# A change to a kernel

A Trainium2 kernel in Tile. Each change is traced through the code before it is run; then its result is given, and at the end why.

## The inputs

From the reference program:

~~~python
D_MODEL = 1024
BATCH = 1
SEQ = 1024
DEPTH = 1
RWKV_HEAD_DIM = 64
RWKV_DIM = D_MODEL // 2
RWKV_HEADS = RWKV_DIM // RWKV_HEAD_DIM
DECAY_LORA = 64
AAA_LORA = 64
GN_EPS = 64e-5
NSA_HEAD_DIM = 64
NSA_DIM = D_MODEL // 2
NSA_Q_HEADS = NSA_DIM // NSA_HEAD_DIM
NSA_KV_GROUPS = 2
NSA_GROUP_SIZE = NSA_Q_HEADS // NSA_KV_GROUPS
NSA_KV_DIM = NSA_KV_GROUPS * NSA_HEAD_DIM
CMP_BLOCK = 32
CMP_STRIDE = 16
CMP_HIDDEN = 256
SEL_BLOCK = 64
N_SELECT = 16
WINDOW = 512
Q_BLOCK = 128
ROPE_THETA = 500000.0
ROPE_DIM = NSA_HEAD_DIM // 4
MEM_LEN = 256
X_HEADS = 4
X_HEAD_DIM = D_MODEL // X_HEADS
D_FF = 2816
CONV_WIDTH = 3
LN_EPS = 1e-5
ALPHA = (2 * DEPTH) ** 0.25
BETA = (8 * DEPTH) ** -0.25
NEG = -1e30
BIG = 1e30
RWKV_COLS = 3 * RWKV_DIM + DECAY_LORA + AAA_LORA
NSA_COLS = NSA_DIM + 6 * NSA_KV_DIM + 3 * NSA_Q_HEADS
GATE_COLS = 2 * D_MODEL
N_IN = RWKV_COLS + NSA_COLS + GATE_COLS
kernel_name = 'hybrid_rwkv7_nsa_deepnorm_layer'
_first_inputs = setup_inputs
~~~

The reference program's inputs, by name, type and shape:

~~~text
x: float32 [1, 1024, 1024]
mem: float32 [1, 256, 1024]
w_in: float32 [1, 1024, 5016]
rwkv_mu: float32 [1, 1664]
rwkv_w0: float32 [1, 512]
rwkv_w2: float32 [1, 64, 512]
rwkv_a0: float32 [1, 512]
rwkv_a2: float32 [1, 64, 512]
rwkv_k_k: float32 [1, 512]
rwkv_k_a: float32 [1, 512]
rwkv_r_k: float32 [1, 8, 64]
rwkv_gn_g: float32 [1, 512]
rwkv_gn_b: float32 [1, 512]
nsa_pe_k: float32 [1, 32, 64]
nsa_pe_v: float32 [1, 32, 64]
nsa_ck_w1: float32 [1, 2048, 256]
nsa_ck_w2: float32 [1, 256, 64]
nsa_cv_w1: float32 [1, 2048, 256]
nsa_cv_w2: float32 [1, 256, 64]
merge_p_a: float32 [1, 512, 1024]
merge_p_b: float32 [1, 512, 1024]
mix_w_o: float32 [1, 1024, 1024]
ln1_g: float32 [1, 1024]
ln1_b: float32 [1, 1024]
xa_wq: float32 [1, 1024, 1024]
xa_wk: float32 [1, 1024, 1024]
xa_wv: float32 [1, 1024, 1024]
xa_wo: float32 [1, 1024, 1024]
ln2_g: float32 [1, 1024]
ln2_b: float32 [1, 1024]
ffn_w_up: float32 [1, 1024, 5632]
ffn_conv_w: float32 [1, 3, 5632]
ffn_conv_b: float32 [1, 5632]
ffn_w_down: float32 [1, 2816, 1024]
ln3_g: float32 [1, 1024]
ln3_b: float32 [1, 1024]
~~~

## The kernel

This version passes the check below. Parts that the changes do not touch are left out, as marked.

~~~python
import math
from contextlib import ExitStack
import numpy as np
import concourse.bass as bass
import concourse.tile as tile
from concourse import mybir
from concourse._compat import with_exitstack
F32 = mybir.dt.float32
F32R = mybir.dt.float32r
AF = mybir.ActivationFunctionType
OP = mybir.AluOpType
AX = mybir.AxisListType
PSUM = bass.MemoryType.PSUM
DRAM = bass.MemoryType.DRAM
P = 128
D = 1024
T = 1024
NT = T // P
HALF = 512
RC = 512
NSA0 = 3 * RC + 128
NSA_COLS = 512 + 6 * 128 + 24
GATE0 = NSA0 + NSA_COLS
FF = 2816
NF = FF // P
CH = 64
NC8 = HALF // CH
MEM = 256
ALPHA = 2.0 ** 0.25
LN_EPS = 1e-5
GN_EPS = 64e-5
DEC = math.exp(-0.5)
NEG = -1e30
X_SCALE = 256.0 ** -0.5
WUNIT = 1024
BRANCHES = (1, 2, 0)
AHEAD = 3
PB = 4
PSPLIT = "ggv"
FILL = (1, 0.9, 0.95, 0.95, 0.95, 0.95, 0.95, 0.95)
FILL0 = 0
PLAN = "mmmmmmmm" "aaaa" "a" "aaaammmm" "mmmmaaaa" "aaaa" "aa" "mmmmaama" "mmaa" "a" "maaammmm" + "aaaam" * 5
LAG = 3
GT = 8
XQ = 3
LC, LS = (2, 2)
GATES1 = (1, 1, 1, 1, 1, 1, 2, 4)
C_ONES = 0
C_GM = 128
C_M16 = 256
C_SCAN = 320
C_COS = C_SCAN + HALF
C_SIN = C_COS + P
C_CAU = C_SIN + P
C_TAIL = C_CAU + P
C_CMP = C_TAIL + P
C_CAUT = C_CMP + T
C_TAILT = C_CAUT + P
C_ANY = C_TAILT + P
C_HOT = C_ANY + 1
C_ID = C_HOT + 3
C_N = C_ID + P
# ... lines 63 to 81 left out
    half = 8
# ... lines 83 to 90 left out
def bc(ap, n):
    return ap[:, None, :].to_broadcast([ap.shape[0], n, ap.shape[1]])
class Act:
    def __init__(self, new, name, nk=8):
        self.h, self.l = [], []
        for a in range(2):
            self.h.append([new([P, 4, HALF], F32R, f"{name}h{a}{b}") for b in range(nk // 4)])
            self.l.append([new([P, 4, HALF], F32R, f"{name}l{a}{b}") for b in range(nk // 4)])
    def mov(self, k, half):
        return self.h[half][k // 4][:, k % 4, :], self.l[half][k // 4][:, k % 4, :]
    def sta(self, k, tt):
        half, q = divmod(tt, 4)
        s = slice(q * P, q * P + P)
        return self.h[half][k // 4][:, k % 4, s], self.l[half][k // 4][:, k % 4, s]
@with_exitstack
def layer_kernel(ctx: ExitStack, tc, I, out, cst):
    nc = tc.nc
    const = ctx.enter_context(tc.tile_pool(name="const", bufs=1))
    sm = ctx.enter_context(tc.tile_pool(name="sm", bufs=4))
    drp = ctx.enter_context(tc.tile_pool(name="drp", bufs=1, space=DRAM))
    cur = {}
    turn = {}
    def opened(name, side="left"):
        st = ExitStack()
        ctx.callback(st.close)
        return st, st.enter_context(tc.tile_pool(name=name, bufs=1, side=side, reuse_waits="tile"))
    def banks(name, **roles):
        if "psum" in cur:
            cur["psum"][0].close()
        st = ExitStack()
        ctx.callback(st.close)
        cur["psum"] = st, st.enter_context(tc.tile_pool(name=name, bufs=1, space=PSUM, reuse_waits="tile"))
        cur["banks"] = roles
    def stt(shape, dt=F32, name="st"):
        return cur["st"].tile(shape, dt, tag="st", name=name, bufs=cur["nst"])
    def b8(shape, dt=F32, name="b8"):
        if "plan" in cur:
            p, n = cur[next(cur["plan"])]
            return p.tile(shape, dt, tag="a8", name=name, bufs=n)
        return cur["b8"].tile(shape, dt, tag="a8", name=name, bufs=cur["n8"])
    def in_turn(key, xs):
        turn[key] = turn.get(key, -1) + 1
        return xs[turn[key] % len(xs)]
    def bank(role, name):
        b = in_turn(role, cur["banks"][role])
        return cur["psum"][1].tile([P, HALF], F32, tag=f"b{b}", name=name, bufs=1)
    def pg(name="pg"):
        return bank("g", name)
    def pss(name="pss"):
        return bank("s", name)
    def pst(name="pst"):
        return bank("t", name)
    def pso(name="pso"):
        return bank("o", name)
    V, S, G, PE, SP = nc.vector, nc.scalar, nc.gpsimd, nc.tensor, nc.sync
    ident = const.tile([P, P], F32, name="ident")
    SP.dma_start(ident, cst[:, C_ID:C_ID + P])
    _, wa = opened("wa", "right")
# ... lines 149 to 152 left out
    epsln = const.tile([P, 1], F32, name="epsln")
    V.memset(epsln, LN_EPS)
    epsgn = const.tile([P, 1], F32, name="epsgn")
    V.memset(epsgn, GN_EPS)
    def mm3(o, lh, ll, rh, rl, start, stop):
        PE.matmul(o, lh, rh, start=start, stop=False)
        PE.matmul(o, lh, rl, start=False, stop=False)
        PE.matmul(o, ll, rh, start=False, stop=stop)
    def split(src, h, l):
        S.activation(h, src, AF.Copy)
        V.tensor_sub(l, src, h.bitcast(F32))
    class W:
        def __init__(self, ku):
            self.ku, self.h, self.l = ku, [], []
        def at(self, k, c, m):
            u, q = divmod(k, self.ku)
            return self.h[u][:, q, c:c + m], self.l[u][:, q, c:c + m]
    def wload(pieces, kt=8):
        n = sum(p.shape[1] for p in pieces)
        w = W(min(kt, WUNIT // n))
        for k0 in range(0, kt, w.ku):
            ku = min(w.ku, kt - k0)
            wp = in_turn("w", cur["w"])
            raw = wp.tile([P, ku, n], F32, tag="raw", bufs=1, name="raw")
            h = wp.tile([P, ku, n], F32R, tag="wh", bufs=2, name="wh")
            l = wp.tile([P, ku, n], F32R, tag="wl", bufs=2, name="wl")
            o = 0
            for p in pieces:
                m = p.shape[1]
                SP.dma_start(raw[:, :, o:o + m], p[k0 * P:(k0 + ku) * P].rearrange("(k p) n -> p k n", p=P))
                o += m
            split(raw, h, l)
            w.h.append(h)
            w.l.append(l)
        return w
    def gemmT(o, w, cc, act, half, m=P, nk=8):
        for k in range(nk):
            mm3(o, *w.at(k, cc, m), *act.mov(k, half), k == 0, k == nk - 1)
    def gemmN(o, act, tt, w, cc, n, nk=8):
        for k in range(nk):
            mm3(o, *act.sta(k, tt), *w.at(k, cc, n), k == 0, k == nk - 1)
    def to_T(src, tt, act):
        half, q = divmod(tt, 4)
        for kh in range(2):
            pt = pst("toT").rearrange("p (k t) -> p k t", t=P)
            for k in range(4):
                PE.transpose(pt[:, k, :], src[:, (kh * 4 + k) * P:(kh * 4 + k + 1) * P], ident)
            sl = slice(q * P, q * P + P)
            split(pt, act.h[half][kh][:, :, sl], act.l[half][kh][:, :, sl])
    win = I["w_in"][0]
    x = I["x"][0]
    xT = Act(lambda sh, dt, n: xp.tile(sh, dt, name=n), "xT")
    xts = []
    def x_load(n):
        for _ in range(n):
            tt = len(xts)
            xt = p0.tile([P, D], F32, tag="xt", name="xt", bufs=6)
            SP.dma_start(xt, x[tt * P:(tt + 1) * P, :])
            xts.append(xt)
# ... lines 212 to 214 left out
    NV = 13 + 28 + 44 + 132 + 32
    pv = const.tile([P, NV], F32, name="pv")
# ... lines 217 to 222 left out
    for gi, grp in enumerate(groups):
        n = sum(r for _, r in grp)
        rows = p0.tile([P, P], F32, name=f"rows{gi}")
# ... lines 226 to 240 left out
    def pc(name, i):
        return pv[:, col[name] + i:col[name] + i + 1]
    ya = drp.tile([RC, T], F32, name="ya")
    yb = drp.tile([512, T], F32, name="yb")
    gscr = drp.tile([2048, T], F32, name="gscr")
    rawn = drp.tile([T, NSA_COLS], F32, name="rawn")
    cso = p0.tile([P, 2 * P], F32, name="cso")
    SP.dma_start(cso, cst[:, C_COS:C_CAU])
    def nsa_proj(cc, n, scale, nh, w=None, ahead=lambda tt: None):
        w = w or wload([win[:, NSA0 + cc:NSA0 + cc + n]])
        for tt in range(NT):
# ... lines 252 to 259 left out
            a = p0.tile([P, nh, 16], F32, name="rpa", tag="rpa", bufs=2)
            b = p0.tile([P, nh, 16], F32, name="rpb", tag="rpb", bufs=2)
# ... lines 262 to 266 left out
    rows_h = [slice(0, 64), slice(64, 128)]
    KHc = [const.tile([P, 64], F32R, name=f"KHc{g}") for g in range(2)]
    KLc = const.tile([67, 2, 64], F32R, name="KLc")
    VC = const.tile([P, 2, 130], F32R, name="VC")
# ... lines 271 to 274 left out
    def windows(cc, pe):
        blk = b8([P, 16, 2, 63], name="blk")
        for g in range(2):
            ev = p0.tile([P, 4, 2, 64], F32, name="ev", tag="ev", bufs=2)
# ... lines 279 to 291 left out
    def compress(bh, bl, w1, w2, is_k):
        ps = pg("cm")
# ... lines 294 to 299 left out
        w2s = sm.tile([P, 2, 64], F32, name="w2s", tag="w2s", bufs=1)
        SP.dma_start(w2s, I[w2][0].rearrange("(j p) d -> p j d", p=P))
        ps = pst("hT").rearrange("p (j i) -> p j i", i=256)
# ... lines 303 to 322 left out
    kscr = drp.tile([D, MEM], F32, name="kscr")
    vscr = drp.tile([MEM, D], F32, name="vscr")
    memh = p0.tile([P, 8, MEM], F32R, name="memh")
    meml = p0.tile([P, 8, MEM], F32R, name="meml")
    def mem_T():
        for mt in range(2):
            m = p0.tile([P, D], F32, tag="xt", name="mem", bufs=6)
            SP.dma_start(m, I["mem"][0][mt * P:(mt + 1) * P, :])
            for kh in range(2):
                pt = pst("mT").rearrange("p (k t) -> p k t", t=P)
                for k in range(4):
                    PE.transpose(pt[:, k, :], m[:, (kh * 4 + k) * P:(kh * 4 + k + 1) * P], ident)
                ms = slice(mt * P, mt * P + P)
                split(pt, memh[:, kh * 4:kh * 4 + 4, ms], meml[:, kh * 4:kh * 4 + 4, ms])
    def mem_k(j):
        w = wload([I["xa_wk"][0][:, j * 256:(j + 1) * 256]])
        for q in range(2):
            ps = pg("mk")
            for k in range(8):
                mm3(ps[:, :MEM], *w.at(k, q * P, P), memh[:, k], meml[:, k], k == 0, k == 7)
            t = stt([P, MEM], name="mks")
            S.activation(t, ps[:, :MEM], AF.Copy)
            SP.dma_start(kscr[j * 256 + q * P:j * 256 + q * P + P, :], t)
    def mem_v(j):
        w = wload([I["xa_wv"][0][:, j * 256:(j + 1) * 256]])
        for mt in range(2):
            ms = slice(mt * P, mt * P + P)
            ps = pg("mv")
            for k in range(8):
                mm3(ps[:, :256], memh[:, k, ms], meml[:, k, ms], *w.at(k, 0, 256), k == 0, k == 7)
            t = stt([P, 256], name="mvs")
            S.activation(t, ps[:, :256], AF.Copy)
            SP.dma_start(vscr[ms, j * 256:(j + 1) * 256], t)
# ... lines 356 to 360 left out
    om = const.tile([P, 17], F32, name="om")
# ... lines 362 to 365 left out
    hbias = const.tile([P, 8], F32, name="hbias")
# ... lines 367 to 386 left out
    def gate_parts():
        while gq:
            j = gq.pop(0)
            w = wload([win[:, GATE0 + j * P:GATE0 + (j + 1) * P]])
            for half in range(2):
# ... lines 392 to 396 left out
                t = cur["st"].tile([P, HALF], F32, tag="gst", name="gst", bufs=1)
# ... lines 398 to 400 left out
    gates = gate_parts()
    def gate_chunk(n=16):
        for _ in range(n):
            next(gates, None)
    scope0.close()
    r_scope, rp = opened("rp")
    cur.update(st=rp, w=[wa])
    banks("ps1", g=[0, 1], s=[2, 3, 6], b=[4], c=[5], o=[7])
    csr = rp.tile([P, C_COS], F32, name="csr")
    SP.dma_start(csr, cst[:, 0:C_COS])
    ones = csr[:, C_ONES:C_ONES + P]
    gmask = csr[:, C_GM:C_GM + P]
    lw = rp.tile([P, RC], F32, name="lw")
    SP.dma_start(lw[0:64, :], I["rwkv_w2"][0])
    SP.dma_start(lw[64:128, :], I["rwkv_a2"][0])
    def e2(name):
        return rp.tile([P, HALF], F32, tag="e", name=name, bufs=9)
    def ex(name):
        return rp.tile([P, HALF], F32, tag="ex", name=name, bufs=6)
    def et(name):
        return rp.tile([P, HALF], F32, tag="et", name=name, bufs=2)
    def ey(name):
        return rp.tile([P, HALF], F32, tag="ey", name=name, bufs=2)
    def ew(name):
        return rp.tile([P, HALF], F32, tag="ew", name=name, bufs=2)
    def ec(name):
        return rp.tile([P, HALF], F32, tag="ec", name=name, bufs=2)
    def k4(name, dt=F32):
        return rp.tile([P, NC8, 2, CH], dt, tag="k4", name=name, bufs=8)
    def k8(name):
        return rp.tile([P, NC8, 2, 2, CH], F32, tag="k8", name=name, bufs=2)
    def kd(name):
        return rp.tile([P, NC8, 2, CH], F32, tag="kd", name=name, bufs=2)
    LO = rp.tile([P, T], F32, name="LO")
    def shifted(ps, dst, idx, half, last):
        S.activation(dst, ps, AF.Identity, scale=om[:, idx:idx + 1])
        V.scalar_tensor_tensor(dst[:, 1:HALF], ps[:, 0:HALF - 1], pc("rwkv_mu", idx), dst[:, 1:HALF], op0=OP.mult, op1=OP.add)
        if half == 0:
            V.tensor_copy(last, ps[:, HALF - 1:HALF])
        else:
            V.scalar_tensor_tensor(dst[:, 0:1], last, pc("rwkv_mu", idx), dst[:, 0:1], op0=OP.mult, op1=OP.add)
    def project(w, cc, idx, dsts):
        last = sm.tile([P, 1], F32, name="last", tag="last", bufs=4)
        for half in range(2):
            ps = pg("prj")
            gemmT(ps, w, cc, xT, half)
            shifted(ps, dsts[half], idx, half, last)
    def inv_norm(sq, bank_, tile_, scale, eps):
        ps = bank_("vs")
        for b in range(4):
            PE.matmul(ps[:, 2 * b:2 * b + 2], sq[:, b * P:(b + 1) * P], ones[:, 0:P:64], start=True, stop=True)
        rs = sm.tile([P, 8], F32, name="rs", tag="rs", bufs=2)
        if eps is None:
            V.tensor_scalar(rs, ps[:, 0:8], scale, 1e-24, op0=OP.mult, op1=OP.max)
            S.activation(rs, rs, AF.Sqrt)
        else:
            S.activation(rs, ps[:, 0:8], AF.Sqrt, scale=scale, bias=eps)
        V.reciprocal(rs, rs)
        w = tile_("w")
        S.activation(w.rearrange("p (a d) -> p a d", d=64), rs[:, :, None].to_broadcast([P, 8, 64]), AF.Copy)
        ps = bank_("bc")
        for b in range(4):
            PE.transpose(ps[:, b * P:(b + 1) * P], w[:, b * P:(b + 1) * P], ident)
        return ps
    zvs = {}
    def rwkv_half(hp, half, X):
        Xr, Xk, Xv = X
        AG, CU, ET, E2, E3 = (e2(n) for n in ("AG", "CU", "ET", "E2", "E3"))
        lo = LO[:, half * HALF:(half + 1) * HALF]
        cs_ = slice(hp * P, hp * P + P)
        ps = pss("pw")
# ... lines 472 to 474 left out
        S.activation(E3, ps, AF.Tanh, scale=0.5, bias=hbias[:, hp:hp + 1])
        G.tensor_scalar(E3, E3, 0.5, 0.5, op0=OP.mult, op1=OP.add)
        S.activation(AG, ps2, AF.Tanh, scale=0.5, bias=hbias[:, 4 + hp:5 + hp])
        G.tensor_scalar(AG, AG, 0.5, 0.5, op0=OP.mult, op1=OP.add)
        r8 = lambda a: a.rearrange("p (c t) -> p c t", t=CH)
        V.tensor_tensor_scan(CU, csr[:, C_SCAN:C_SCAN + HALF], E3, 0.0, op0=OP.mult, op1=OP.add)
        S.activation(ET, CU, AF.Exp, scale=-DEC)
        S.activation(E2, CU, AF.Exp, scale=DEC)
        G.tensor_tensor(E3, CU, E3, op=OP.subtract)
        S.activation(E3, E3, AF.Exp, scale=-DEC)
        TMP, KKN = e2("TMP"), e2("KKN")
        S.activation(TMP, Xk, AF.Square, scale=pc("rwkv_k_k", hp))
        ps = inv_norm(TMP, pss, ew, 64.0, None)
        V.scalar_tensor_tensor(KKN, Xk, pc("rwkv_k_k", hp), ps, op0=OP.mult, op1=OP.mult)
        KP, BH, KH = e2("KP"), e2("BH"), e2("KH")
        S.activation(KP, AG, AF.Identity, scale=pc("rwkv_k_a", hp), bias=om[:, 13 + hp:14 + hp])
        G.tensor_tensor(KP, KP, Xk, op=OP.mult)
        V.tensor_tensor(BH, KKN, AG, op=OP.mult)
        V.tensor_tensor(BH, BH, E2, op=OP.mult)
        V.tensor_tensor(KH, KP, E2, op=OP.mult)
        WC = sm.tile([P, NC8, 1], F32, name="WC", tag="WC", bufs=3)
        G.tensor_copy(WC, r8(ET)[:, :, CH - 1:CH])
        BB, KB_ = e2("BB"), e2("KB")
        wc = r8(ET)[:, :, CH - 1:CH].to_broadcast([P, NC8, CH])
        G.tensor_tensor(r8(BB), r8(BH), wc, op=OP.mult)
        G.tensor_tensor(r8(KB_), r8(KH), wc, op=OP.mult)
        TMP, BV = e2("TMP2"), ec("BV")
        V.scalar_tensor_tensor(TMP, Xr, pc("rwkv_r_k", hp), KP, op0=OP.mult, op1=OP.mult)
        ps = pss("pbo")
        PE.matmul(ps, ones, TMP, start=True, stop=True)
        V.scalar_tensor_tensor(BV, ps, 64.0, Xv, op0=OP.mult, op1=OP.mult)
        AMR = k8("AMR")
        for h, rw in enumerate(rows_h):
            V.scalar_tensor_tensor(AMR[rw, :, 0, h, :], r8(KKN[rw]), -1.0, r8(E3[rw]), op0=OP.mult, op1=OP.mult)
            V.tensor_tensor(AMR[rw, :, 1, h, :], r8(Xr[rw]), r8(ET[rw]), op=OP.mult)
        GB, KS, SV, ZV = k4("GB"), k4("KS"), k4("SV"), k4("ZV")
        zvs[hp, half] = ZV
        if half == 0:
            for h, rw in enumerate(rows_h):
                G.memset(ZV[rw, 0, h, :], 0.0)
        for j in range(2):
            ps = pss("gb").rearrange("p (c a t) -> p c a t", a=2, t=CH)
            for ci in range(4):
                c = 4 * j + ci
# ... lines 519 to 526 left out
            for h in range(2):
                rx = rows_h[1 - h]
                m = gmask[rx].rearrange("p (a t) -> p a t", a=2)[:, None].to_broadcast([64, 4, 2, CH])
                V.tensor_tensor(AMR[rx, 4 * j:4 * j + 4, :, h, :], ps[rx], m, op=OP.mult)
        for src, flip, dsts in ((BB, 0, (KS,)), (KB_, 1, (KS,)), (Xv, 1, (ZV, SV))):
            ps = pss("tr").rearrange("p (c n) -> p c n", n=P)
            for c in range(4):
                PE.transpose(ps[:, c, :], src[:, c * P:(c + 1) * P], ident)
            if src is Xv:
                mv = sm.tile([P, 4, 2], F32, name="vm", tag="vm", bufs=2)
                V.tensor_reduce(mv, ps.rearrange("p c (h d) -> p c h d", h=2), axis=AX.X, op=OP.add)
            for q, rq in enumerate(rows_h):
                for h in range(2):
                    ro = rows_h[1 - h] if flip else rows_h[h]
                    for dst in dsts:
                        o, i = dst[ro, q:NC8:2, h, :], ps[rq, :, h * 64:h * 64 + 64]
                        if src is Xv:
                            m = mv[rq, :, h][:, :, None].to_broadcast([64, 4, 64])
                            V.scalar_tensor_tensor(o, m, -1.0 / 64, i, op0=OP.mult, op1=OP.add)
                        else:
                            S.activation(o, i, AF.Copy)
        LT = GB[:, :, 0, :]
        d1 = drp.tile([8, NC8, 16, 16], F32, name="d1", tag="d1", bufs=2)
        d2 = drp.tile([2, 8, NC8, 16, 16], F32, name="d2", tag="d2", bufs=2)
# ... lines 551 to 554 left out
        LB = rp.tile([64, 16, 16], F32, name="LB", tag="LB", bufs=1)
        SP.dma_start(LB, d1.rearrange("a c s t -> (a c) s t"))
        DB = rp.tile([64, 2, 16, 16], F32, name="DB", tag="DB", bufs=1)
        G.memset(DB[:, 0], 0.0)
        G.memset(DB[:, 0].rearrange("p a b -> p (a b)")[:, 0:256:17], 1.0)
        tmp = rp.tile([64, 240], F32, name="stmp", tag="stmp", bufs=1)
# ... lines 561 to 566 left out
        UU, DD, EE = r8(et("UU")), r8(et("DD")), kd("EE")
        QQ = UU
        G.memset(DD, 0.0)
        G.memset(EE, 0.0)
        for hb in range(8):
            r0 = (hb // 4) * 64 + (hb % 4) * 16
            cc = (hb % 4) * 16
            for w in range(2):
                SP.dma_start((DD, EE[:, :, hb // 4, :])[w][r0:r0 + 16, :, cc:cc + 16], d2[w, hb].rearrange("c s t -> s c t"))
        G.tensor_tensor(UU, LT, bc(csr[:, C_M16:C_M16 + 64], NC8), op=OP.mult)
        yield
        ps = bank("b", "q1").rearrange("p (c d) -> p c d", d=CH)
        for c in range(NC8):
            for rw in rows_h:
                PE.matmul(ps[rw, c, :], UU[rw, c], DD[rw, c], start=True, stop=True)
        S.activation(QQ, ps, AF.Copy)
        ps = bank("b", "d1").rearrange("p (c d) -> p c d", d=CH)
        for c in range(NC8):
            for h in range(2):
                a = slice(h * 64, h * 64 + 32)
                PE.matmul(ps[a, c, 0:32], EE[a, c, h, 0:32], QQ[a, c, 0:32], start=True, stop=True)
        for h in range(2):
            a = slice(h * 64, h * 64 + 32)
            V.tensor_tensor(DD[a, :, 0:32], DD[a, :, 0:32], ps[a, :, 0:32], op=OP.add)
        ps = bank("b", "e1").rearrange("p (c d) -> p c d", d=CH)
        for c in range(NC8):
            for h, rw in enumerate(rows_h):
                PE.matmul(ps[rw, c, :], QQ[rw, c], EE[rw, c, h], start=True, stop=True)
        for h, rw in enumerate(rows_h):
            V.tensor_tensor(EE[rw, :, h], EE[rw, :, h], ps[rw], op=OP.add)
        ps = bank("b", "q2").rearrange("p (c d) -> p c d", d=CH)
        for c in range(NC8):
            for h in range(2):
                a, b = slice(h * 64, h * 64 + 32), slice(h * 64 + 32, h * 64 + 64)
                PE.matmul(ps[b, c, 0:32], LT[a, c, 32:64], DD[a, c, 0:32], start=True, stop=True)
        for h in range(2):
            b = slice(h * 64 + 32, h * 64 + 64)
            S.activation(QQ[b, :, 0:32], ps[b, :, 0:32], AF.Copy)
        ps = bank("b", "e2").rearrange("p (c d) -> p c d", d=CH)
        for c in range(NC8):
            for h in range(2):
                a, b = slice(h * 64, h * 64 + 32), slice(h * 64 + 32, h * 64 + 64)
                PE.matmul(ps[a, c, 0:32], QQ[b, c, 0:32], EE[b, c, h, 32:64], start=True, stop=True)
        for h in range(2):
            a = slice(h * 64, h * 64 + 32)
            V.tensor_copy(EE[a, :, h, 32:64], ps[a, :, 0:32])
        yield
        nxt = zvs.get((hp, half + 1))
        pair = lambda t: t.rearrange("p h d -> p (h d)")
        for c in range(NC8):
            ps = bank("c", "x")
            PE.matmul(ps[:, 0:P], pair(AMR[:, c, 0]), pair(ZV[:, c]), start=True, stop=True)
            XS = sm.tile([P, P], F32, name="XS", tag="XS", bufs=2)
            V.tensor_copy(XS, ps[:, 0:P])
            ps = bank("c", "sa")
            PE.matmul(ps[:, 0:P], pair(EE[:, c]), XS, start=True, stop=True)
            V.tensor_copy(SV[0:64, c, 0, :], ps[0:64, 0:64])
            S.activation(SV[64:128, c, 1, :], ps[64:128, 64:128], AF.Copy)
            if not (half == 1 and c == NC8 - 1):
                ps = bank("c", "z")
                PE.matmul(ps[:, 0:P], pair(KS[:, c]), pair(SV[:, c]), start=True, stop=True)
                for h, rw in enumerate(rows_h):
                    dst = ZV[rw, c + 1, h, :] if c < NC8 - 1 else nxt[rw, 0, h, :]
                    V.scalar_tensor_tensor(dst, ZV[rw, c, h, :], WC[rw, c, :], ps[rw, h * 64:h * 64 + 64], op0=OP.mult, op1=OP.add)
        psy = pso("psy")
        for c in range(NC8):
# ... lines 633 to 637 left out
        Y = ey("Y")
        S.activation(Y, psy, AF.Copy)
        Y2 = ey("Y2")
        S.activation(Y2, Y, AF.Square)
        ps = inv_norm(Y2, pso, ew, 1.0, epsgn)
        V.tensor_tensor(Y, Y, ps, op=OP.mult)
        S.activation(Y, Y, AF.Identity, scale=pc("rwkv_gn_g", hp), bias=pc("rwkv_gn_b", hp))
        G.tensor_tensor(Y, Y, BV, op=OP.add)
        SP.dma_start(ya[hp * P:(hp + 1) * P, half * HALF:(half + 1) * HALF], Y)
    def wc_(a, n=P):
        return win[:, a:a + n]
    def piece(a):
        return wload([wc_(a)]), 0
    project(*piece(3 * RC), 12, [LO[:, 0:HALF], LO[:, HALF:T]])
    S.activation(LO[0:64, :], LO[0:64, :], AF.Tanh)
    Xs, its = {}, {}
    def pre(i):
        hp, half = divmod(i, 2)
        if half == 0:
            Xs[hp] = [[ex(f"X{a}{j}") for j in range(3)] for a in range(2)]
            for j in range(3):
                project(*piece(j * RC + hp * P), j * 4 + hp, [Xs[hp][a][j] for a in range(2)])
        its[i] = rwkv_half(hp, half, Xs[hp][half])
        next(its[i])
    pre(0)
    pre(1)
    next(its[0])
    for i in range(8):
        with tc.high_priority(offset=100000):
            next(its[i], None)
            if i < 7:
                next(its[i + 1])
        if i < 6:
            pre(i + 2)
        for _ in range(GATES1[i]):
            gate_chunk()
# ... lines 674 to 677 left out
    mkr = npl.tile([P, C_ANY - C_CAU], F32R, name="mkr")
    idr = npl.tile([P, P], F32R, name="idr")
    V.tensor_copy(idr, ident)
    flags = npl.tile([P, 4], F32, name="flags")
# ... lines 682 to 685 left out
    KL = npl.tile([67, 2, 2, T], F32R, name="KL")
    for br, cc in enumerate((768, 1024)):
        kl_ = b8([P, NT, P], name="kld")
        G.dma_start(kl_, rawn[:, cc:cc + P].rearrange("(a p) c -> p a c", p=P))
        KHt = npl.tile([P, 2, T], F32R, name=f"KHt{br}")
# ... lines 691 to 703 left out
        VV = npl.tile([P, NT, 2, 129], F32R, name=f"VV{br}")
# ... lines 705 to 712 left out
    def queries(qb):
        qr = stt([P, 4, 2, 64], name="qr")
        src = rawn[qb * P:(qb + 1) * P, 0:512].rearrange("t (g r d) -> g t r d", g=2, r=4)
        for g in range(2):
            SP.dma_start(qr[:, :, g, :], src[g])
        gr = sm.tile([P, 8, 3], F32, name="gr", tag="gr", bufs=3)
        SP.dma_start(gr, rawn[qb * P:(qb + 1) * P, 1280:1304].rearrange("t (h c) -> t h c", c=3))
        S.activation(gr, gr, AF.Exp, scale=-1.0)
        V.tensor_scalar(gr, gr, 1.0, None, op0=OP.add)
# ... lines 722 to 724 left out
        ps = pst("qT").rearrange("p (r t) -> p r t", t=P)
        for r in range(4):
            PE.transpose(ps[:, r, :], qr[:, r].rearrange("p g d -> p (g d)"), ident)
        Q = npl.tile([P, 8, P], F32R, tag="q", bufs=2, name="Q")
        Q2 = b8([67, 2, 4, P], F32R, name="Q2")
        for g, rw in enumerate(rows_h):
# ... lines 731 to 735 left out
    def span(qb, br):
        lo = max(0, qb - 4) if br == 2 else 0
        return lo, 1 if br == 0 else qb + 1 - lo
    nms = [npl.tile([P, 4, 67], F32R, name=f"nm{i}") for i in range(2)]
    for t_ in nms:
        V.memset(t_.bitcast(F32), 0.0)
    def maxima(qb, g, Q, Q2):
        pad = in_turn("nm", nms)
        nm = pad[:, :, 64:67]
        for br in (1, 2, 0):
# ... lines 746 to 749 left out
            if nk > HALF:
                part = sm.tile([P, 2, 4], F32, name="part", tag="part", bufs=3)
# ... lines 752 to 777 left out
        ps = pst("row")
# ... lines 779 to 782 left out
    def weights(qb, g, br, kb, Q, Q2):
# ... lines 784 to 797 left out
        hl = npl.tile([P, 4, P], F32R, tag="ph", bufs=PB, name="ph")
        h = hl[:kw]
        l = npl.tile([P, 4, P], F32R, tag="pl", bufs=PB, name="pl") if br else hl[64:128]
        e = npl.tile([P, 4, P], F32, tag="pe", bufs=3, name="pe")[:kw]
# ... lines 802 to 808 left out
    LTURN = [G.tensor_tensor if c == "g" else V.tensor_tensor for c in PSPLIT]
    def values(qb, g, br, kb, h, l, po, gr, O):
# ... lines 811 to 813 left out
        due = [f for n, f in late if n <= 0]
# ... lines 815 to 826 left out
        t = npl.tile([65, HALF], F32, name="po1", tag="po1", bufs=2)
# ... lines 828 to 830 left out
    def combined(qb, g, br, t, gr, O):
        ps = pst("poT")[:, 0:260].rearrange("p (r n) -> p r n", n=65)
        for r in range(4):
            PE.transpose(ps[:, r, :], t[:, r * P:(r + 1) * P], ident[0:65, 0:65])
        rs = sm.tile([P, 4], F32, name="prs", tag="prs", bufs=4)
# ... lines 836 to 838 left out
        first = br == BRANCHES[0]
        o = d if first else npl.tile([P, 4, 64], F32, name="po2", tag="po2", bufs=2)
# ... lines 841 to 845 left out
    def stored(qb, O):
        ps = pst("oT")
        for k in range(4):
            PE.transpose(ps[:, k * P:(k + 1) * P], O[:, 2 * k:2 * k + 2, :].rearrange("p h d -> p (h d)"), ident)
        t = stt([P, 4, P], name="o1")
        S.activation(t, ps.rearrange("p (k t) -> p k t", t=P), AF.Copy)
        cur["upper"] = qb <= 4
        S.dma_start(yb[:, qb * P:(qb + 1) * P].rearrange("(k p) t -> p k t", p=P), t)
    macc = []
    def y_load(src, half, y, new):
        for k in range(4):
            t = new([P, HALF], name="yld")
            SP.dma_start(t, src[k * P:(k + 1) * P, half * HALF:(half + 1) * HALF])
            split(t, y.h[half][0][:, k], y.l[half][0][:, k])
    def y_act(yp):
        return Act(lambda sh, dt, n: yp.tile(sh, dt, tag=n, bufs=1, name=n), "y", nk=4)
    def gate_load(i, k, half, new):
        gt = new([P, HALF], name="gl")
        (S if i else SP).dma_start(gt, gscr[i * D + k * P:i * D + (k + 1) * P, half * HALF:(half + 1) * HALF])
        return gt
    def fillers():
# ... lines 867 to 870 left out
        ml = lambda sh, name: npl.tile(sh, F32, tag="ml", bufs=2, name=name)
        y = y_act(yp)
        macc.extend([yp.tile([P, 4, HALF], F32, name=f"macc{a}{b}") for b in range(2)] for a in range(2))
        for half in range(2):
# ... lines 875 to 914 left out
    def fill(n):
        owed[0] += n
        while owed[0] >= 1:
            next(more, None)
            owed[0] -= 1
    qs = {NT - 1: queries(NT - 1)}
    outs = {}
    def blocks(qb, g):
        if g == 0:
            outs[qb] = npl.tile([P, 8, 64], F32, tag="O", bufs=2, name="O")
        Q, Q2, gr = qs[qb]
        for br in BRANCHES:
            po = pso("po")
            for kb in range(span(qb, br)[1]):
                pend.append((qb, g, br, kb, *weights(qb, g, br, kb, Q, Q2), po, gr, outs[qb]))
                if len(pend) > AHEAD:
                    values(*pend.pop(0))
                yield
    pend = []
    items = [(qb, g) for qb in reversed(range(NT)) for g in range(2)]
    for _ in maxima(NT - 1, 0, *qs[NT - 1][:2]):
# ... lines 936 to 940 left out
        gen = iter(()) if nq is None else maxima(nq, ng, *qs[nq][:2])
        nb = sum(span(qb, br)[1] for br in BRANCHES)
        did = 0
        for z, _ in enumerate(blocks(qb, g)):
# ... lines 945 to 948 left out
        for _ in gen:
# ... lines 950 to 955 left out
    ml = lambda sh, name: npl.tile(sh, F32, tag="ph", bufs=PB, name=name)
# ... lines 957 to 967 left out
    _, mp = opened("mp")
    _, wb = opened("wb")
    _, sp = opened("sp")
# ... lines 971 to 976 left out
    def merged(half, k, m):
        mh, ml = mT.h[half][k // 4][:, k % 4, :], mT.l[half][k // 4][:, k % 4, :]
        S.activation(mh, m, AF.Copy, scale=0.5)
        V.scalar_tensor_tensor(ml, m, 0.5, mh.bitcast(F32), op0=OP.mult, op1=OP.subtract)
# ... lines 981 to 984 left out
        ps = pg("mg")
        gemmT(ps, w[j], (k % 2) * P, y, 0, nk=4)
        V.scalar_tensor_tensor(g, g, 1.0, ps, op0=OP.add, op1=OP.mult)
# ... lines 988 to 990 left out
    _, ap_ = opened("ap")
    cur["a"] = ap_, 9
    def layer_norm(acc, gname, bname, dst):
# ... lines 994 to 996 left out
        def rows(tt):
            r = acc[tt // 2][:, tt % 2, :]
            bs = sm.tile([P, 2, 6], F32, name="bs", tag="bs", bufs=2)
            mv = sm.tile([P, 3], F32, name="mv", tag="mv", bufs=2)
# ... lines 1001 to 1013 left out
        return rows
    def residual(src, order):
        acc = [b8([P, 2, D], name="acc") for _ in range(4)]
        for i in order:
            SP.dma_start(acc[i], src[i * 256:(i + 1) * 256, :].rearrange("(a p) d -> p a d", p=P))
        return acc
    def out_proj(a, wname, res, gname, bname, dst=None, order=range(NT)):
        acc = residual(res, [tt // 2 for tt in order[::2]])
        norm = layer_norm(acc, gname, bname, dst)
        nT = Act(b8, "nT")
        def add(w, j, tt):
            ps = pg("op")
            gemmN(ps[:, :256], a, tt, w, 0, 256)
            v = acc[tt // 2][:, tt % 2, j * 256:(j + 1) * 256]
            V.scalar_tensor_tensor(v, v, ALPHA, ps[:, :256], op0=OP.mult, op1=OP.add)
# ... lines 1029 to 1044 left out
    x1 = drp.tile([T, D], F32, name="x1")
    x1T, _ = out_proj(mT, "mix_w_o", x, "ln1_g", "ln1_b", x1, order=(4, 5, 6, 7, 0, 1, 2, 3))
    qh = [b8([P, 2, T], F32R, f"xqh{h}") for h in range(4)]
    ql = [b8([P, 2, T], F32R, f"xql{h}") for h in range(4)]
    def x_query(h):
        w = wload([I["xa_wq"][0][:, h * 256:(h + 1) * 256]])
        for half in range(2):
            for q in range(2):
                ps = pg("xq")
                gemmT(ps, w, q * P, x1T, half)
                hs = slice(half * HALF, (half + 1) * HALF)
                split(ps, qh[h][:, q, hs], ql[h][:, q, hs])
    def x_front(h, half):
        ps = []
        for q2 in range(2):
# ... lines 1060 to 1064 left out
            nm = sm.tile([P, 4], F32, name="xnm", tag="xnm", bufs=3)
# ... lines 1066 to 1074 left out
    def x_back(h, half, ps):
        PT = []
# ... lines 1077 to 1106 left out
        for half in range(2):
# ... lines 1108 to 1115 left out
    wup, wdn = I["ffn_w_up"][0], I["ffn_w_down"][0]
    def conv(ps, half, ci, last):
        c = stt([P, HALF], name="cv")
        S.activation(c, ps, AF.Identity, scale=pc("cw2", ci), bias=pc("ffn_conv_b", ci))
        for s, nme in ((1, "cw1"), (2, "cw0")):
            V.scalar_tensor_tensor(c[:, s:], ps[:, :HALF - s], pc(nme, ci), c[:, s:], op0=OP.mult, op1=OP.add)
            if half:
                V.scalar_tensor_tensor(c[:, 0:s], last[:, 2 - s:2], pc(nme, ci), c[:, 0:s], op0=OP.mult, op1=OP.add)
        if not half:
            V.tensor_copy(last, ps[:, HALF - 2:HALF])
        return c
    f = 0
    for n in (2, 4, 4, 4, 4, 4):
        done = f + n == NF
# ... lines 1130 to 1132 left out
        for i in range(n):
            w = wload([wup[:, (f + i) * P:(f + i + 1) * P], wup[:, FF + (f + i) * P:FF + (f + i + 1) * P]])
            gt = b8([P, 2, T], F32R, "gT")
            last = [sm.tile([P, 2], F32, name="cl", tag="cl", bufs=6) for _ in range(2)]
# ... lines 1137 to 1147 left out
        def add(w, j, tt):
            ps = pg("dn")
            ts_ = slice(tt * P, tt * P + P)
            for k in range(n):
                mm3(ps, gts[k][:, 0, ts_], gts[k][:, 1, ts_], *w.at(k, 0, HALF), k == 0, k == n - 1)
            v = acc[tt // 2][:, tt % 2, j * HALF:(j + 1) * HALF]
            V.scalar_tensor_tensor(v, v, 1.0 if f else ALPHA, ps, op0=OP.mult, op1=OP.add)
# ... lines 1155 to 1167 left out
_INS = ['x', 'mem', 'w_in', 'rwkv_mu', 'rwkv_w0', 'rwkv_w2', 'rwkv_a0', 'rwkv_a2', 'rwkv_k_k', 'rwkv_k_a',
# ... lines 1169 to 1171 left out
def kernel(**inputs):
# ... lines 1173 to 1176 left out
    for name in _INS:
        a = np.ascontiguousarray(inputs[name])
        arrays[f"in_{name}_dram"] = a
        aps[name] = nc.dram_tensor(f"in_{name}_dram", a.shape, mybir.dt.from_np(a.dtype), kind="ExternalInput").ap()
    arrays["in_const_dram"] = shape_constants()
    cst = nc.dram_tensor("in_const_dram", (P, C_N), F32, kind="ExternalInput").ap()
    out = nc.dram_tensor("out_0_dram", (1, T, D), F32, kind="ExternalOutput").ap()
# ... lines 1184 to 1188 left out
~~~

## The check

Each version is built for the chip and then run in the instruction-level simulator with its race detector on. The run must end, and the outputs must be finite and agree with the reference within bounds. A version can fail by a data race, a semaphore race, a deadlock, NaN or inf, wrong values, a read of memory that it has not written, or a refusal by the build. The simulator fills memory that was never written with NaN and refuses most reads of bytes that still belong to an earlier tile. Tile gives a tile its slot at its first write; tiles of one tag take their slots in the order in which the code first writes them, while other ready work may be reordered; a deadlock over slots is found when the kernel is built.

## Change 1, to the kernel above

~~~diff
--- before.py
+++ after.py
@@ -43,6 +43,8 @@
 LAG = 3
 GT = 8
 XQ = 3
+L_DENSE = 0.69
+L_SUBST = 28
 LC, LS = (2, 2)
 GATES1 = (1, 1, 1, 1, 1, 1, 2, 4)
 C_ONES = 0
@@ -443,9 +445,12 @@
         last = sm.tile([P, 1], F32, name="last", tag="last", bufs=4)
         for half in range(2):
             ps = pg("prj")
-            gemmT(ps, w, cc, xT, half)
-            shifted(ps, dsts[half], idx, half, last)
-    def inv_norm(sq, bank_, tile_, scale, eps):
+            for k in range(8):
+                mm3(ps, *w.at(k, cc, P), *xT.mov(k, half), k == 0, k == 7)
+                if k == 7:
+                    shifted(ps, dsts[half], idx, half, last)
+                yield L_DENSE, 0
+    def norm_sums(sq, bank_, tile_, scale, eps):
         ps = bank_("vs")
         for b in range(4):
             PE.matmul(ps[:, 2 * b:2 * b + 2], sq[:, b * P:(b + 1) * P], ones[:, 0:P:64], start=True, stop=True)
@@ -458,13 +463,19 @@
         V.reciprocal(rs, rs)
         w = tile_("w")
         S.activation(w.rearrange("p (a d) -> p a d", d=64), rs[:, :, None].to_broadcast([P, 8, 64]), AF.Copy)
+        return w
+    def norm_back(w, bank_):
         ps = bank_("bc")
         for b in range(4):
             PE.transpose(ps[:, b * P:(b + 1) * P], w[:, b * P:(b + 1) * P], ident)
         return ps
     zvs = {}
-    def rwkv_half(hp, half, X):
-        Xr, Xk, Xv = X
+    r8 = lambda a: a.rearrange("p (c t) -> p c t", t=CH)
+    pair = lambda t: t.rearrange("p h d -> p (h d)")
+    class Half:
+        pass
+    def operands(i):
+        u, (hp, half) = units[i], divmod(i, 2)
         AG, CU, ET, E2, E3 = (e2(n) for n in ("AG", "CU", "ET", "E2", "E3"))
         lo = LO[:, half * HALF:(half + 1) * HALF]
         cs_ = slice(hp * P, hp * P + P)
@@ -476,15 +487,20 @@
         G.tensor_scalar(E3, E3, 0.5, 0.5, op0=OP.mult, op1=OP.add)
         S.activation(AG, ps2, AF.Tanh, scale=0.5, bias=hbias[:, 4 + hp:5 + hp])
         G.tensor_scalar(AG, AG, 0.5, 0.5, op0=OP.mult, op1=OP.add)
-        r8 = lambda a: a.rearrange("p (c t) -> p c t", t=CH)
         V.tensor_tensor_scan(CU, csr[:, C_SCAN:C_SCAN + HALF], E3, 0.0, op0=OP.mult, op1=OP.add)
         S.activation(ET, CU, AF.Exp, scale=-DEC)
         S.activation(E2, CU, AF.Exp, scale=DEC)
         G.tensor_tensor(E3, CU, E3, op=OP.subtract)
         S.activation(E3, E3, AF.Exp, scale=-DEC)
+        yield 1.3, 0.5
+        while not have(projections, hp):
+            yield 0, 0.5
+        Xr, Xk, Xv = Xs[hp][half]
         TMP, KKN = e2("TMP"), e2("KKN")
         S.activation(TMP, Xk, AF.Square, scale=pc("rwkv_k_k", hp))
-        ps = inv_norm(TMP, pss, ew, 64.0, None)
+        w = norm_sums(TMP, pss, ew, 64.0, None)
+        yield 1.0, 4.5
+        ps = norm_back(w, pss)
         V.scalar_tensor_tensor(KKN, Xk, pc("rwkv_k_k", hp), ps, op0=OP.mult, op1=OP.mult)
         KP, BH, KH = e2("KP"), e2("BH"), e2("KH")
         S.activation(KP, AG, AF.Identity, scale=pc("rwkv_k_a", hp), bias=om[:, 13 + hp:14 + hp])
@@ -498,20 +514,23 @@
         wc = r8(ET)[:, :, CH - 1:CH].to_broadcast([P, NC8, CH])
         G.tensor_tensor(r8(BB), r8(BH), wc, op=OP.mult)
         G.tensor_tensor(r8(KB_), r8(KH), wc, op=OP.mult)
-        TMP, BV = e2("TMP2"), ec("BV")
+        TMP = e2("TMP2")
         V.scalar_tensor_tensor(TMP, Xr, pc("rwkv_r_k", hp), KP, op0=OP.mult, op1=OP.mult)
-        ps = pss("pbo")
-        PE.matmul(ps, ones, TMP, start=True, stop=True)
-        V.scalar_tensor_tensor(BV, ps, 64.0, Xv, op0=OP.mult, op1=OP.mult)
+        u.X, u.KKN, u.E3, u.ET, u.BH, u.KH, u.BB, u.KB, u.TMP, u.WC = (Xr, Xk, Xv), KKN, E3, ET, BH, KH, BB, KB_, TMP, WC
+        yield 0.5, 6.0
+    def couplings(me):
+        u, (hp, half) = units[me], divmod(me, 2)
+        (Xr, Xk, Xv), KKN, E3, ET, BH, KH, BB, KB_, TMP = u.X, u.KKN, u.E3, u.ET, u.BH, u.KH, u.BB, u.KB, u.TMP
         AMR = k8("AMR")
         for h, rw in enumerate(rows_h):
             V.scalar_tensor_tensor(AMR[rw, :, 0, h, :], r8(KKN[rw]), -1.0, r8(E3[rw]), op0=OP.mult, op1=OP.mult)
             V.tensor_tensor(AMR[rw, :, 1, h, :], r8(Xr[rw]), r8(ET[rw]), op=OP.mult)
         GB, KS, SV, ZV = k4("GB"), k4("KS"), k4("SV"), k4("ZV")
-        zvs[hp, half] = ZV
+        u.AMR, u.GB, u.KS, u.SV, u.ZV = AMR, GB, KS, SV, ZV
         if half == 0:
             for h, rw in enumerate(rows_h):
                 G.memset(ZV[rw, 0, h, :], 0.0)
+        yield 0, 5.0
         for j in range(2):
             ps = pss("gb").rearrange("p (c a t) -> p c a t", a=2, t=CH)
             for ci in range(4):
@@ -528,23 +547,7 @@
                 rx = rows_h[1 - h]
                 m = gmask[rx].rearrange("p (a t) -> p a t", a=2)[:, None].to_broadcast([64, 4, 2, CH])
                 V.tensor_tensor(AMR[rx, 4 * j:4 * j + 4, :, h, :], ps[rx], m, op=OP.mult)
-        for src, flip, dsts in ((BB, 0, (KS,)), (KB_, 1, (KS,)), (Xv, 1, (ZV, SV))):
-            ps = pss("tr").rearrange("p (c n) -> p c n", n=P)
-            for c in range(4):
-                PE.transpose(ps[:, c, :], src[:, c * P:(c + 1) * P], ident)
-            if src is Xv:
-                mv = sm.tile([P, 4, 2], F32, name="vm", tag="vm", bufs=2)
-                V.tensor_reduce(mv, ps.rearrange("p c (h d) -> p c h d", h=2), axis=AX.X, op=OP.add)
-            for q, rq in enumerate(rows_h):
-                for h in range(2):
-                    ro = rows_h[1 - h] if flip else rows_h[h]
-                    for dst in dsts:
-                        o, i = dst[ro, q:NC8:2, h, :], ps[rq, :, h * 64:h * 64 + 64]
-                        if src is Xv:
-                            m = mv[rq, :, h][:, :, None].to_broadcast([64, 4, 64])
-                            V.scalar_tensor_tensor(o, m, -1.0 / 64, i, op0=OP.mult, op1=OP.add)
-                        else:
-                            S.activation(o, i, AF.Copy)
+            yield 1.6, 1.0
         LT = GB[:, :, 0, :]
         d1 = drp.tile([8, NC8, 16, 16], F32, name="d1", tag="d1", bufs=2)
         d2 = drp.tile([2, 8, NC8, 16, 16], F32, name="d2", tag="d2", bufs=2)
@@ -565,7 +568,6 @@
         G.tensor_copy(DB[:, 1], DB[:, 0].rearrange("p a b -> p b a"))
         SP.dma_start(d2.rearrange("w a c s t -> (a c) w (s t)"), DB.rearrange("p w s t -> p w (s t)"))
         UU, DD, EE = r8(et("UU")), r8(et("DD")), kd("EE")
-        QQ = UU
         G.memset(DD, 0.0)
         G.memset(EE, 0.0)
         for hb in range(8):
@@ -574,12 +576,43 @@
             for w in range(2):
                 SP.dma_start((DD, EE[:, :, hb // 4, :])[w][r0:r0 + 16, :, cc:cc + 16], d2[w, hb].rearrange("c s t -> s c t"))
         G.tensor_tensor(UU, LT, bc(csr[:, C_M16:C_M16 + 64], NC8), op=OP.mult)
-        yield
+        u.UU, u.DD, u.EE, u.clock = UU, DD, EE, clock[0] + L_SUBST
+        for src, flip, dsts in ((BB, 0, (KS,)), (KB_, 1, (KS,)), (Xv, 1, (ZV, SV))):
+            ps = pss("tr").rearrange("p (c n) -> p c n", n=P)
+            for c in range(4):
+                PE.transpose(ps[:, c, :], src[:, c * P:(c + 1) * P], ident)
+            if src is Xv:
+                mv = sm.tile([P, 4, 2], F32, name="vm", tag="vm", bufs=2)
+                V.tensor_reduce(mv, ps.rearrange("p c (h d) -> p c h d", h=2), axis=AX.X, op=OP.add)
+            for q, rq in enumerate(rows_h):
+                for h in range(2):
+                    ro = rows_h[1 - h] if flip else rows_h[h]
+                    for dst in dsts:
+                        o, v = dst[ro, q:NC8:2, h, :], ps[rq, :, h * 64:h * 64 + 64]
+                        if src is Xv:
+                            m = mv[rq, :, h][:, :, None].to_broadcast([64, 4, 64])
+                            V.scalar_tensor_tensor(o, m, -1.0 / 64, v, op0=OP.mult, op1=OP.add)
+                        else:
+                            S.activation(o, v, AF.Copy)
+            yield 0.5, 0.8
+        if me >= 2:
+            while not outputs_[me - 2].done:
+                yield 0, 0.5
+        u.BV = ec("BV")
+        ps = pss("pbo")
+        PE.matmul(ps, ones, TMP, start=True, stop=True)
+        V.scalar_tensor_tensor(u.BV, ps, 64.0, Xv, op0=OP.mult, op1=OP.mult)
+        yield 1.1, 0
+    def inverse(i):
+        u = units[i]
+        UU, DD, EE, LT = u.UU, u.DD, u.EE, u.GB[:, :, 0, :]
+        QQ = UU
         ps = bank("b", "q1").rearrange("p (c d) -> p c d", d=CH)
         for c in range(NC8):
             for rw in rows_h:
                 PE.matmul(ps[rw, c, :], UU[rw, c], DD[rw, c], start=True, stop=True)
         S.activation(QQ, ps, AF.Copy)
+        yield 0.8, 1.2
         ps = bank("b", "d1").rearrange("p (c d) -> p c d", d=CH)
         for c in range(NC8):
             for h in range(2):
@@ -588,12 +621,14 @@
         for h in range(2):
             a = slice(h * 64, h * 64 + 32)
             V.tensor_tensor(DD[a, :, 0:32], DD[a, :, 0:32], ps[a, :, 0:32], op=OP.add)
+        yield 0.5, 1.2
         ps = bank("b", "e1").rearrange("p (c d) -> p c d", d=CH)
         for c in range(NC8):
             for h, rw in enumerate(rows_h):
                 PE.matmul(ps[rw, c, :], QQ[rw, c], EE[rw, c, h], start=True, stop=True)
         for h, rw in enumerate(rows_h):
             V.tensor_tensor(EE[rw, :, h], EE[rw, :, h], ps[rw], op=OP.add)
+        yield 0.8, 0.8
         ps = bank("b", "q2").rearrange("p (c d) -> p c d", d=CH)
         for c in range(NC8):
             for h in range(2):
@@ -602,6 +637,7 @@
         for h in range(2):
             b = slice(h * 64 + 32, h * 64 + 64)
             S.activation(QQ[b, :, 0:32], ps[b, :, 0:32], AF.Copy)
+        yield 0.5, 1.0
         ps = bank("b", "e2").rearrange("p (c d) -> p c d", d=CH)
         for c in range(NC8):
             for h in range(2):
@@ -610,24 +646,33 @@
         for h in range(2):
             a = slice(h * 64, h * 64 + 32)
             V.tensor_copy(EE[a, :, h, 32:64], ps[a, :, 0:32])
-        yield
-        nxt = zvs.get((hp, half + 1))
-        pair = lambda t: t.rearrange("p h d -> p (h d)")
+        yield 0.5, 1.2
+    def recurrence(i):
+        u, (hp, half) = units[i], divmod(i, 2)
+        AMR, EE, KS, SV, ZV, WC = u.AMR, u.EE, u.KS, u.SV, u.ZV, u.WC
         for c in range(NC8):
             ps = bank("c", "x")
             PE.matmul(ps[:, 0:P], pair(AMR[:, c, 0]), pair(ZV[:, c]), start=True, stop=True)
             XS = sm.tile([P, P], F32, name="XS", tag="XS", bufs=2)
             V.tensor_copy(XS, ps[:, 0:P])
+            yield 0.3, 1.2
             ps = bank("c", "sa")
             PE.matmul(ps[:, 0:P], pair(EE[:, c]), XS, start=True, stop=True)
             V.tensor_copy(SV[0:64, c, 0, :], ps[0:64, 0:64])
             S.activation(SV[64:128, c, 1, :], ps[64:128, 64:128], AF.Copy)
+            yield 0.3, 1.4
             if not (half == 1 and c == NC8 - 1):
                 ps = bank("c", "z")
                 PE.matmul(ps[:, 0:P], pair(KS[:, c]), pair(SV[:, c]), start=True, stop=True)
+                while c == NC8 - 1 and not couplings_[i + 1].done:
+                    yield 0, 0.5
                 for h, rw in enumerate(rows_h):
-                    dst = ZV[rw, c + 1, h, :] if c < NC8 - 1 else nxt[rw, 0, h, :]
+                    dst = ZV[rw, c + 1, h, :] if c < NC8 - 1 else units[i + 1].ZV[rw, 0, h, :]
                     V.scalar_tensor_tensor(dst, ZV[rw, c, h, :], WC[rw, c, :], ps[rw, h * 64:h * 64 + 64], op0=OP.mult, op1=OP.add)
+                yield 0.3, 1.8
+    def outputs(i):
+        u, (hp, half) = units[i], divmod(i, 2)
+        AMR, GB, SV, ZV = u.AMR, u.GB, u.SV, u.ZV
         psy = pso("psy")
         for c in range(NC8):
             for h, rw in enumerate(rows_h):
@@ -635,42 +680,72 @@
         for c in range(NC8):
             for h, rw in enumerate(rows_h):
                 PE.matmul(psy[rw, c * CH:(c + 1) * CH], SV[rw, c, h, :], GB[rw, c, 1, :], start=False, stop=c == NC8 - 1)
+        u.out = True
         Y = ey("Y")
         S.activation(Y, psy, AF.Copy)
         Y2 = ey("Y2")
         S.activation(Y2, Y, AF.Square)
-        ps = inv_norm(Y2, pso, ew, 1.0, epsgn)
+        yield 2.8, 2.5
+        w = norm_sums(Y2, pso, ew, 1.0, epsgn)
+        yield 1.0, 4.0
+        ps = norm_back(w, pso)
         V.tensor_tensor(Y, Y, ps, op=OP.mult)
         S.activation(Y, Y, AF.Identity, scale=pc("rwkv_gn_g", hp), bias=pc("rwkv_gn_b", hp))
-        G.tensor_tensor(Y, Y, BV, op=OP.add)
+        G.tensor_tensor(Y, Y, u.BV, op=OP.add)
         SP.dma_start(ya[hp * P:(hp + 1) * P, half * HALF:(half + 1) * HALF], Y)
+        yield 0.5, 0
     def wc_(a, n=P):
         return win[:, a:a + n]
     def piece(a):
         return wload([wc_(a)]), 0
-    project(*piece(3 * RC), 12, [LO[:, 0:HALF], LO[:, HALF:T]])
-    S.activation(LO[0:64, :], LO[0:64, :], AF.Tanh)
-    Xs, its = {}, {}
-    def pre(i):
-        hp, half = divmod(i, 2)
-        if half == 0:
-            Xs[hp] = [[ex(f"X{a}{j}") for j in range(3)] for a in range(2)]
-            for j in range(3):
-                project(*piece(j * RC + hp * P), j * 4 + hp, [Xs[hp][a][j] for a in range(2)])
-        its[i] = rwkv_half(hp, half, Xs[hp][half])
-        next(its[i])
-    pre(0)
-    pre(1)
-    next(its[0])
-    for i in range(8):
-        with tc.high_priority(offset=100000):
-            next(its[i], None)
-            if i < 7:
-                next(its[i + 1])
-        if i < 6:
-            pre(i + 2)
-        for _ in range(GATES1[i]):
-            gate_chunk()
+    clock = [0.0]
+    units = [Half() for _ in range(8)]
+    Xs = {}
+    class Task:
+        def __init__(self, gen, may=lambda: True, urgent=False):
+            self.gen, self.may, self.urgent, self.started, self.done, self.due = gen, may, urgent, False, False, 0.0
+        def ready(self):
+            if not self.started:
+                self.started = self.may()
+                self.due = max(self.due, clock[0])
+            return self.started and self.due <= clock[0]
+        def step(self):
+            with tc.high_priority(offset=100000) if self.urgent else ExitStack():
+                r = next(self.gen, None)
+            if r is None:
+                self.done = True
+            else:
+                clock[0] += r[0]
+                self.due = clock[0] + r[1]
+    have = lambda tasks, i: tasks[i].done
+    def decays():
+        yield from project(*piece(3 * RC), 12, [LO[:, 0:HALF], LO[:, HALF:T]])
+        S.activation(LO[0:64, :], LO[0:64, :], AF.Tanh)
+    def projected(hp):
+        Xs[hp] = [[ex(f"X{a}{j}") for j in range(3)] for a in range(2)]
+        for j in (1, 0, 2):
+            yield from project(*piece(j * RC + hp * P), j * 4 + hp, [Xs[hp][a][j] for a in range(2)])
+    def gates_timed():
+        for _ in gates:
+            yield L_DENSE, 0
+    first = Task(decays())
+    projections = [Task(projected(hp), (lambda hp=hp: first.done if hp == 0 else couplings_[2 * hp - 1].done)) for hp in range(4)]
+    operands_ = [Task(operands(i), (lambda i=i: first.done if i == 0 else couplings_[i - 1].done)) for i in range(8)]
+    couplings_ = [Task(couplings(i), (lambda i=i: operands_[i].done and (i < 1 or inverses[i - 1].done) and (i < 2 or hasattr(units[i - 2], "out")))) for i in range(8)]
+    inverses = [Task(inverse(i), (lambda i=i: couplings_[i].done and clock[0] >= units[i].clock)) for i in range(8)]
+    recurrences = [Task(recurrence(i), (lambda i=i: inverses[i].done)) for i in range(8)]
+    outputs_ = [Task(outputs(i), (lambda i=i: recurrences[i].done)) for i in range(8)]
+    wide = Task(gates_timed())
+    classes = (recurrences, outputs_, inverses, couplings_, operands_, [first], projections, [wide])
+    with tc.manual_schedule(engines={mybir.EngineType.PE}):
+        while not all(t.done for t in outputs_):
+            for tasks in classes:
+                t = next((t for t in tasks if not t.done), None)
+                if t is not None and t.ready():
+                    t.step()
+                    break
+            else:
+                clock[0] += 0.25
     r_scope.close()
     n_scope, npl = opened("npl")
     cur.update(st=npl, nst=2, b8=npl, n8=2, w=[wa])
~~~

### Trace

1. Hunks in order.
- Constants `L_DENSE = 0.69` and `L_SUBST = 28` are added.
- `project` becomes a generator that yields after each k, with its `pg("prj")` tile (role g, banks 0 and 1) open.
- `inv_norm` splits into `norm_sums` and `norm_back` (roles s or o, tags `rs`, `ew`).
- `rwkv_half` splits into `operands` (tag `e` bufs 9, `WC` bufs 3, role s), `couplings` (`k8` 2, `k4` 8, `et` 2, `kd` 2, `ec` 2, role s), `inverse` (bank 4), `recurrence` (bank 5, `XS`) and `outputs` (bank 7, `ey`, `ew`).
- Transposes of BB, KB and Xv move after the d1/d2 round trip; `BV` moves to the end of `couplings`.
- `pre` and the loop with `GATES1` are replaced by `Task` objects, a simulated clock, and `tc.manual_schedule(engines={mybir.EngineType.PE})`.

2. Tag `e`. Are 13 tiles per unit legal with 9 slots? Live at the end of `operands` are ET, E3, KKN, BH, KH, BB, KB and TMP2, with KP just dying: nine at most while KB and TMP2 are written. AG, CU, E2 and TMP have had their last readers by then. The next unit's AG is created only after `couplings_[i - 1].done`, and every reader of the earlier tiles, `PE.matmul(ps, ones, TMP, ...)` included, is emitted before that. Closed by the `may` of `operands_`.

3. Tags `k4`, `k8`, `kd`, `et`. Four `k4` tiles per unit in 8 slots allow two units. Couplings of unit 2 need unit 0's GB, KS, SV and ZV released; `hasattr(units[i - 2], "out")` demands that outputs(0) has emitted the psy matmuls, and recurrence 0 is done before those. AMR and EE close the same way. UU and DD fill both `et` slots; `inverses[i - 1].done` comes before the next pair. No reader is left behind on PE.

4. `ec` and `WC`. BV of unit 2 needs BV of unit 0 read: `while not outputs_[me - 2].done` stands directly before `u.BV = ec("BV")`. outputs(0) needs recurrence(0), whose last trip waits for `couplings_[1].done`; couplings(1) finished before couplings(2) began, since each class steps its first task that is not done. No cycle among the Python tasks. WC has three slots: units i, i+1 and the prepared i+2. Fits.

5. State handover. `units[i + 1].ZV[rw, 0, h, :]` is written at c = 7 of half 0. The Xv transposes write `dst[ro, q:NC8:2, h, :]` on the flipped rows, while the handover writes `ZV[rw, ..., h]` on the straight rows: disjoint bytes. For half 0 `G.memset(ZV[rw, 0, h, :], 0.0)` supplies the start state. `units[i + 1].ZV` exists because of the while on `couplings_[i + 1].done`. No unwritten read is seen.

6. Role s (banks 2, 3, 6). Can two tasks interleave on it? operands(i+1) starts after couplings(i) ends, and couplings(i+1) after operands(i+1) ends, so they alternate. Each s tile is completed by PE before the yield that follows it. Bank 4 serves only `inverse`, bank 5 only `recurrence`, bank 7 only `outputs`, each one task at a time. The z tile of bank 5 at c = 7 stays unread while waiting, but couplings(i+1) does not use bank 5. Closed.

7. Role g, banks 0 and 1, each `bufs=1`. `project` now yields with an unfinished accumulation. Who else takes `g`? `gate_parts` is partly left out; its lines 392 to 396, with its PSUM tile and its yield, are not printed. What is printed: it loops `for half in range(2)`, the pool has roles g, s, b, c, o only, and gate_chunk advances 16 steps. Its timing `yield L_DENSE, 0` equals that of one k of `project`: three 512-column matmuls at about 0.215 µs by the Trainium skill's warm gap, about 0.65 µs. With D = 8 k tiles and two halves, 16 steps are one j. So a step of `gates` is most plausibly one k of an open group of eight, in a g bank.

8. Can a gate step run in the middle of a projection? After a project yield of `(L_DENSE, 0)`, `due` equals the clock, so the projection is ready again, and it stands before `[wide]` in `classes`. No.

9. Can a projection start in the middle of a gate group? projections[1] becomes startable when `couplings_[1].done`. Nothing ties that moment to a gate boundary. Between projections[0] ending and couplings(1) ending lie the wait `clock[0] >= units[0].clock` (28 time units) and many yields with latencies of 0.5 to 6; `wide` takes one step in each idle place. Its count at that instant is arbitrary modulo 8. The same happens again at couplings 3 and 5, unless gates have run out.

10. A concrete trip: wide has issued k = 0..3 of a half into bank 0. projections[1] begins: half 0 takes `in_turn("g")` → bank 1, eight k, `shifted` reads it. Half 1 takes bank 0. Its first matmul needs the slot of the gate tile. That tile is released only after its k = 4..7 matmuls and its evacuation. `wide` cannot emit those until all 48 steps of the projection are done.

11. Would another order save it? Before the change PE work could be reordered, so the gate's later matmuls could go ahead. Now `tc.manual_schedule` names PE, so PE's sequence is taken as the code emits it: project half 1, k = 0 before gate k = 4. The former waits for the slot release, the release waits for the latter. That is a cycle, and the bank has only one slot. If the gate is in bank 1, the parity mirrors and half 1 still returns to it. Tiles of tag `b0` are first written in code order, which offers no way out either.

12. Weight slots in the same situation: the gate's `wh` holds one of two slots, and the three projections use the other in turn, each released after its two halves. Possible with a free slot, so it adds no fault of its own.

13. Remaining places. `norm_back` reads `w` after a yield; tag `ew` has two slots, for one operands task and one outputs task. ex tiles: six per hp, all readers of the previous hp's six emitted by `couplings_[2 * hp - 1].done`. The `urgent` flag is never set; harmless. Whether leftover gates are drained after the loop lies in lines left out.

14. Weighing. The task graph itself terminates and data dependencies hold. The fault is two interleaved users of banks 0 and 1 under a fixed PE order: a slot cycle whenever any of three projection starts falls within a gate group. It rests on the inferred yield per k in hidden lines, supported by the 16-step chunk and the 0.69 timing. Alignment by chance at all three starts is unlikely. The forecast is a deadlock over PSUM slots, found at build.

Verdict before the run: it deadlocks (chance of passing: 23 in 100).

### Result

The version deadlocked.

~~~text
DeadlockException: Deadlock detected!
Tile gr_9842 (needed by I-9843, InstDMACopy from kernel.py::794) is waiting for a slot of tag 'gr' (without tag= or offset=, a tile's tag is its name) of pool 'sm' (bufs=3); all of that tag's slots are held by gr_8118, gr_8562, gr_9256.
Tile EE_4435 (needed by I-4437, InstMemset from kernel.py::572) is waiting for a slot of tag 'kd' of pool 'rp' (bufs=2); all of that tag's slots are held by EE_3062, EE_3606.
Tile DD_4434 (needed by I-4436, InstMemset from kernel.py::571) is waiting for a slot of tag 'et' of pool 'rp' (bufs=2); all of that tag's slots are held by DD_3605, UU_3604.
Tile wh_3803 (needed by I-3806, InstActivation from kernel.py::164) is waiting for a slot of tag 'wh' (without tag= or offset=, a tile's tag is its name) of pool 'wa' (bufs=2); all of that tag's slots are held by wh_3512, wh_3716.
Tile raw_3972 (needed by I-3975, InstDMACopy from kernel.py::184) is waiting for a slot of tag 'raw' (without tag= or offset=, a tile's tag is its name) of pool 'wa' (bufs=1); all of that tag's slots are held by raw_3802.
Tile ZV_4269 (needed by I-4270, InstMemset from kernel.py::532) is waiting for a slot of tag 'k4' of pool 'rp' (bufs=8); all of that tag's slots are held by GB_2924, GB_3446, KS_2925, KS_3447, SV_2926, SV_3448, ZV_2927, ZV_3449.
Tile prj_3762 (needed by I-3763, InstMatmult from kernel.py::160) is waiting for a slot of tag 'b0' of pool 'ps1' (bufs=1); all of that tag's slots are held by gt_3517.
Tile DB_4971 (needed by I-4972, InstMemset from kernel.py::561) is waiting for a slot of tag 'DB' (without tag= or offset=, a tile's tag is its name) of pool 'rp' (bufs=1); all of that tag's slots are held by DB_4397.
If the tiles on a line above must be live at the same time, raise bufs= for their tag or give some of them another tag.
  line 1259, in kernel: with tile.TileContext(nc) as tc:
~~~

## Trying a fix

Steps 9 to 11 found it: `prj_3762`, needed by I-3763, waits for tag `b0` of `ps1` (`bufs=1`), held by the open gate tile `gt_3517`. Projections and gates need separate banks. The loop should also end only once `wide` is done, lest a gate group stay open.

~~~diff
--- before.py
+++ after.py
@@ -408,5 +408,5 @@
     r_scope, rp = opened("rp")
     cur.update(st=rp, w=[wa])
-    banks("ps1", g=[0, 1], s=[2, 3, 6], b=[4], c=[5], o=[7])
+    banks("ps1", p=[0], g=[1], s=[2, 3, 6], b=[4], c=[5], o=[7])
     csr = rp.tile([P, C_COS], F32, name="csr")
     SP.dma_start(csr, cst[:, 0:C_COS])
@@ -445,5 +445,5 @@
         last = sm.tile([P, 1], F32, name="last", tag="last", bufs=4)
         for half in range(2):
-            ps = pg("prj")
+            ps = bank("p", "prj")
             for k in range(8):
                 mm3(ps, *w.at(k, cc, P), *xT.mov(k, half), k == 0, k == 7)
@@ -739,5 +739,5 @@
     classes = (recurrences, outputs_, inverses, couplings_, operands_, [first], projections, [wide])
     with tc.manual_schedule(engines={mybir.EngineType.PE}):
-        while not all(t.done for t in outputs_):
+        while not (wide.done and all(t.done for t in outputs_)):
             for tasks in classes:
                 t = next((t for t in tasks if not t.done), None)
~~~

A suspended gate group now holds only bank 1, and each projection half reuses bank 0 after `shifted`, already emitted, has read it. Eight banks stay in use. An open gate holds one `wh` and one `wl` slot, leaving one for the projection. The risks are that the hidden gate lines likely, but not certainly, use role g, and that another slot cycle under the fixed PE order was masked by this one. Chance of passing: 84 in 100.

The patched version passed the check.

The run confirms that the separate banks cure the slot cycle for the check; the patched version was not run on a chip. "Projections and gates need separate banks" is too strong: starting projections only between finished gate groups would also do. Projections and gates each give up alternating two banks, so a group's first matmul waits for the previous group's read. The gates' use of role g was a guess at left-out lines. The `wide.done` condition was not tested alone, so its need is unproven.

## Why change 1 failed

With PE in `tc.manual_schedule`, its instructions keep the order in which the tasks emit them. A new tile can then take a one-slot bank only if every matmul into the old tile is emitted before the new tile's first matmul. The read that releases the old tile runs on another engine, which the call does not name. It may be emitted later, but it must not depend on PE work that stands behind the new tile's first matmul. The one slot per bank comes from the code; the fixed order is read from the name `manual_schedule` and fits the deadlock. Before the change `project` ran whole, `gate_chunk` advanced 16 steps together, and PE work could be reordered.

On a chip. The build stops while the instructions are being ordered, so no program exists and nothing reaches a chip.

The trace in hindsight. The forecast was right, and steps 9 to 11 decided it. Steps 7, 9 and 10 rested on left-out lines of `gate_parts`: one k per yield and a `g` bank were inferred. The message settles that a gate tile held a bank that projections use, and the passing run with role `p` split off supports the inference about role g. The group of eight is still inferred. Step 11 credits free PE order for the earlier safety; emission in whole chunks mattered too. The leftover gates of step 13 stay open; the patched version finishes `wide` inside the loop. No second fault showed.

To carry over. When whole accumulation groups become generators interleaved under a fixed PE order, check every yield that leaves a PSUM tile open: until the group's last matmul is emitted, no other task may emit a matmul into a new tile of that one-slot bank, and the read that frees the bank must not depend on PE work emitted behind such a matmul.
